# A change to a kernel

A Trainium2 kernel in Tile for eight cores. Each change is traced through the code before it is run; then its result is given, and at the end why.

## The inputs

From the reference program:

~~~python
D_MODEL = 1024
BATCH = 1
SEQ = 1024
DEPTH = 1
D_MIX = D_MODEL
SB_HEADS = 8
HEAD_DIM = 64
SB_WIDTH = SB_HEADS * HEAD_DIM
CONV_GROUPS = 8
CONV_WIDTH = D_MIX - SB_WIDTH
CONV_K = 3
SB_BLOCK = 128
N_KEYS = 128
N_EXPERTS = N_KEYS * N_KEYS
PEER_HEADS = 8
PEER_DK = 256
D_HALF = PEER_DK // 2
PEER_TOPK = 16
PEER_CHUNK = 128
EPS = 1e-6
kernel_name = "hymba_sb_conv_peer_block"
_drawn_inputs = setup_float32
def setup_float32(seed: int = 0) -> dict:
    key = jax.random.key(0)
    ks = jax.random.split(key, 14)
    f32 = jnp.float32
    nrm = lambda k, shape, s: jax.random.normal(k, shape, f32) * s
    gain = lambda k, shape: 1.0 + 0.02 * jax.random.normal(k, shape, f32)
    return {
        "x": jax.random.normal(ks[0], (BATCH, SEQ, D_MODEL), f32),
        "mix_norm_g": gain(ks[1], (DEPTH, D_MODEL)),
        "w_in": nrm(ks[2], (DEPTH, D_MODEL, 3 * SB_WIDTH + 3 * CONV_WIDTH), D_MODEL ** -0.5),
        "conv_w": nrm(ks[3], (DEPTH, CONV_K, CONV_WIDTH), 0.5),
        "conv_b": nrm(ks[4], (DEPTH, CONV_WIDTH), 0.02),
        "attn_out_g": gain(ks[5], (DEPTH, SB_WIDTH)),
        "conv_out_g": gain(ks[6], (DEPTH, CONV_WIDTH)),
        "w_out": nrm(ks[7], (DEPTH, D_MIX, D_MODEL), D_MIX ** -0.5),
        "ffn_norm_g": gain(ks[8], (DEPTH, D_MODEL)),
        "peer_wq": nrm(ks[9], (DEPTH, D_MODEL, PEER_HEADS * PEER_DK), D_MODEL ** -0.5),
        "peer_keys": nrm(ks[10], (DEPTH, 2, PEER_HEADS, N_KEYS, D_HALF), D_HALF ** -0.5),
        "peer_u": nrm(ks[11], (DEPTH, N_EXPERTS, D_MODEL), D_MODEL ** -0.5),
        "peer_v": nrm(ks[12], (DEPTH, N_EXPERTS, D_MODEL), 0.5),
        "final_norm_g": gain(ks[13], (D_MODEL,)),
    }
def setup_float32(seed=0):
    import zlib
    import numpy as np
    out = dict(_drawn_inputs(seed))
    spreads = {}
    factors = {}
    for name, (base, spread) in spreads.items():
        noise = np.random.default_rng([zlib.crc32(name.encode()), seed]).standard_normal(out[name].shape)
        drawn = base * np.exp(spread * noise) if base else spread * noise
        out[name] = __import__('jax').numpy.asarray(drawn.astype(out[name].dtype))
    for name, factor in factors.items():
        out[name] = (out[name] * factor).astype(out[name].dtype)
    return out
def setup_inputs():
    return {k: jnp.asarray(v).astype(jnp.bfloat16) for k, v in setup_float32(0).items()}
~~~

## The kernel

This version passes the check below.

~~~python
import concourse.bass as bass
from concourse import mybir
from concourse.kernels.custom_comms.mesh import tile_mesh_reducescatter_device
ACT = mybir.ActivationFunctionType
OP = mybir.AluOpType
BF = mybir.dt.bfloat16
F32 = mybir.dt.float32
I32 = mybir.dt.int32
AX = mybir.AxisListType
GROUPS = [list(range(8))]
def input_shard_spec():
    return {
        "peer_u": (None, ("core_a", "core_b", "hbm"), None),
        "peer_v": (None, ("core_a", "core_b", "hbm"), None),
    }
def kernel(tc, ins, outs):
    nc = tc.nc
    x_d = ins["x"][0]
    w_in_d = ins["w_in"][0]
    w_out_d = ins["w_out"][0]
    wq_d = ins["peer_wq"][0]
    keys_d = ins["peer_keys"][0]
    u_d = ins["peer_u"][0]
    v_d = ins["peer_v"][0]
    out_d = outs[0][0]
    pid = nc.sync.partition_id()
    def exchange(out_ap, in_ap, stream=None, **pat):
        with tc.collective(replica_groups=GROUPS, shared_outs=[out_ap], sems=1, stream=stream) as cc:
            (recv,) = cc.sems
            inc = cc.remote_dma_broadcast_einops(out_ap, in_ap, remote_sem=recv, **pat)
            cc.wait_inc(recv, inc, acquire=[out_ap])
    pers_cm = tc.sbuf_pool(name="pers", bufs=1)
    pers = pers_cm.__enter__()
    ps_cm = tc.psum_pool(name="psum", bufs=1)
    ps = ps_cm.__enter__()
    def mm_tile(shape=(128, 512), dt=F32):
        return ps.tile(list(shape), dt, name="mm", tag="mm", bufs=3)
    def ut_tile(shape=(128, 8, 128), dt=BF):
        return ps.tile(list(shape), dt, name="ut", tag="ut", bufs=2)
    def av_tile(shape=(128, 512), dt=F32):
        return ps.tile(list(shape), dt, name="av", tag="av", bufs=1)
    def w_tile(shape=(128, 512), dt=F32):
        return ps.tile(list(shape), dt, name="wps", tag="wps", bufs=2)
    def after(inst, target):
        tc.add_manual_dep(inst.ins, target.ins.name, mybir.DependencyInfo(mybir.DependencyClass.Sync, mybir.DependencyReason.DATA), reason="order")
    ut_cm = tc.sbuf_pool(name="utp", bufs=1, side="right")
    utp = ut_cm.__enter__()
    wsrc = pers.tile([128, 512], BF, name="wsrc")
    nc.vector.memset(wsrc[:], 0.0)
    negones = pers.tile([128, 128], BF, name="negones")
    nc.vector.memset(negones[:], -1.0)
    df = pers.tile([128, 128], F32, name="df")
    di = ii = pers.tile([128, 128], I32, name="ii")
    nc.gpsimd.iota(di[:], [[1, 128]], base=0, channel_multiplier=-1)
    nc.vector.tensor_copy(df[:], di[:])
    ident = pers.tile([128, 128], BF, name="ident")
    nc.vector.tensor_single_scalar(ident[:], df[:], 0.0, op=OP.is_equal)
    mhalf = pers.tile([128, 1], F32, name="mhalf")
    nc.vector.memset(mhalf[:], -0.5)
    nc.gpsimd.iota(ii[:], [[1, 128]], base=0, channel_multiplier=0)
    cmask = pers.tile([128, 128], BF, name="cmask")
    negL = pers.tile([128, 128], BF, name="negL")
    half2 = pers.tile([128, 2], BF, name="half2")
    pair = pers.tile([128, 128], F32, name="pair")
    identf = pers.tile([128, 128], F32, name="identf")
    iot = pers.tile([128, 128, 16], BF, name="iot")
    def consts_attention():
        nc.vector.tensor_single_scalar(cmask[:], df[:], 0.0, op=OP.is_gt)
        nc.vector.tensor_scalar(negL[:], df[:], 0.0, -1.0, op0=OP.is_le, op1=OP.mult)
        nc.vector.memset(half2[:], 0.0)
        nc.vector.memset(half2[0:64, 0:1], 1.0)
        nc.vector.memset(half2[64:128, 1:2], 1.0)
    def consts_iot(tmp):
        iob = tmp.tile([128, 128], BF, name="iob")
        nc.vector.tensor_copy(iob[:], ii[:])
        nc.vector.tensor_copy(iot[:], iob[:].unsqueeze(2).to_broadcast([128, 128, 16]))
    def consts_sel(tmp):
        nc.vector.memset(eps[:], 1e-6)
        pai = tmp.tile([128, 64], I32, name="pai")
        nc.gpsimd.iota(pai[:], [[0, 64]], base=0, channel_multiplier=1)
        nc.vector.tensor_scalar(pai[:], pai[:], 15, 2, op0=OP.bitwise_and, op1=OP.logical_shift_left)
        paf = tmp.tile([128, 64], F32, name="paf")
        iaf = tmp.tile([128, 64], F32, name="iaf")
        nc.vector.tensor_copy(paf[:], pai[:])
        nc.vector.tensor_copy(iaf[:], ii[:, 0:64])
        nc.vector.tensor_tensor(out=paf[:], in0=iaf[:], in1=paf[:], op=OP.subtract)
        for dq in range(4):
            nc.vector.tensor_single_scalar(sel[:, dq, :], paf[:], float(dq), op=OP.is_equal)
    def consts_pair(tmp):
        pmi = tmp.tile([64, 64], I32, name="pmi")
        nc.gpsimd.iota(pmi[:], [[0, 64]], base=0, channel_multiplier=1)
        nc.vector.tensor_single_scalar(pmi[:], pmi[:], 2, op=OP.logical_shift_right)
        pmf = tmp.tile([64, 64], F32, name="pmf")
        nc.vector.tensor_copy(pmf[:], pmi[:])
        iof = tmp.tile([64, 64], F32, name="iof")
        nc.vector.tensor_single_scalar(pmi[:], ii[0:64, 0:64], 2, op=OP.logical_shift_right)
        nc.vector.tensor_copy(iof[:], pmi[:])
        nc.vector.tensor_tensor(out=pair4[:], in0=iof[:], in1=pmf[:], op=OP.is_equal)
    def spread_gain_a(tmp):
        s4i = tmp.tile([4, 64], I32, name="s4i")
        nc.vector.tensor_single_scalar(s4i[:], ii[0:4, 0:64], 3, op=OP.bitwise_and)
        s4f = tmp.tile([4, 64], F32, name="s4f")
        nc.vector.tensor_copy(s4f[:], s4i[:])
        sel4 = tmp.tile([4, 64], BF, name="sel4")
        nc.vector.tensor_scalar(sel4[:], s4f[:], df[0:4, 0:1], 0.0, op0=OP.add, op1=OP.is_equal)
        return sel4
    def spread_gain_b(sel4):
        fgp = w_tile([64, 256])
        nc.tensor.matmul(fgp[:], lhsT=sel4[:], rhs=fraw[:], start=True, stop=True)
        nc.vector.tensor_copy(fg[:], fgp[:])
    UT = utp.tile([128, 16, 8, 128], BF, name="UT")
    xn_all = [utp.tile([128, 8, 8, 64], BF, name=f"xn_all{h}") for h in range(2)]
    xnT = [pers.tile([128, 8, 64], BF, name=f"xnT{h}") for h in range(2)]
    x1 = [pers.tile([128, 512], F32, name=f"x1_{h}") for h in range(2)]
    keysT = pers.tile([128, 16, 128], BF, name="keysT")
    fg = pers.tile([64, 256], BF, name="fg")
    sel = pers.tile([128, 4, 64], BF, name="sel")
    pair4 = pers.tile([64, 64], F32, name="pair4")
    eps = pers.tile([64, 1], F32, name="eps")
    dr_cm = tc.tile_pool(name="dram", bufs=1, space=bass.MemoryType.DRAM)
    dr = dr_cm.__enter__()
    x1d = [dr.tile([64, 1024], F32, name=f"x1d{h}") for h in range(2)]
    gT = pers.tile([128, 24], F32, name="gT")
    cT = pers.tile([128, 4], F32, name="cT")
    def rstd(ms, scale, rows):
        t = pers.tile([128, ms.shape[1]], F32, name="rs_t", tag="rs_t", bufs=4)
        r = pers.tile([128, ms.shape[1]], F32, name="rs_r", tag="rs_r", bufs=4)
        nc.vector.tensor_scalar(t[:rows], ms, scale, 1e-6, op0=OP.mult, op1=OP.add)
        nc.gpsimd.tensor_tensor(out=r[:rows], in0=t[:rows], in1=mhalf[:rows].to_broadcast([rows, ms.shape[1]]), op=OP.pow)
        return r
    mid_cm = tc.sbuf_pool(name="mid", bufs=1)
    mid = mid_cm.__enter__()
    wq = [mid.tile([128, 4, 2048], BF, name=f"wq{k}", offset=16384 * k) for k in range(2)]
    wout = mid.tile([128, 8, 1024], BF, name="wout", offset=32768)
    us_cm = tc.sbuf_pool(name="ustp", bufs=1, side="right", reuse_waits="tile")
    us = us_cm.__enter__()
    fc_cm = tc.sbuf_pool(name="frontC", bufs=1)
    fc = fc_cm.__enter__()
    fa_cm = tc.sbuf_pool(name="frontA", bufs=1)
    fa = fa_cm.__enter__()
    graw = fc.tile([24, 128], BF, name="graw")
    nc.scalar.dma_start(out=graw[0:8, :], in_=ins["mix_norm_g"][0].rearrange("(r f) -> r f", r=8))
    nc.scalar.dma_start(out=graw[8:16, :], in_=ins["ffn_norm_g"][0].rearrange("(r f) -> r f", r=8))
    nc.scalar.dma_start(out=graw[16:24, 0:64], in_=ins["attn_out_g"][0].rearrange("(r f) -> r f", r=8))
    nc.scalar.dma_start(out=graw[16:24, 64:128], in_=ins["conv_out_g"][0].rearrange("(r f) -> r f", r=8))
    fraw = fc.tile([4, 256], BF, name="fraw")
    nc.scalar.dma_start(out=fraw[:], in_=ins["final_norm_g"].rearrange("(q c) -> q c", q=4))
    craw = fc.tile([4, 128], BF, name="craw")
    nc.gpsimd.memset(craw[:], 0.0)
    xt = []
    def load_x(n):
        t = mid.tile([128, 1024], BF, name=f"xt{n}", offset=2048 * n)
        nc.sync.dma_start(out=t[:], in_=x_d[n * 128:(n + 1) * 128, :])
        xt.append(t)
    wS = fa.tile([128, 8, 3, 2, 64], BF, name="wS")
    w_in_v = w_in_d.rearrange("(c p) (s f) -> p c s f", p=128, s=6)
    def load_w(s):
        nc.sync.dma_start(out=wS[:, :, s % 3, s // 3, :], in_=w_in_v[:, :, s, bass.ds(pid * 64, 64)])
    load_x(0)
    load_x(1)
    load_w(0)
    load_w(3)
    load_x(2)
    load_x(3)
    load_w(1)
    load_w(4)
    x_own = [fc.tile([128, 512], BF, name=f"xown{h}") for h in range(2)]
    def load_own(h):
        for dh in range(2):
            nc.sync.dma_start(out=x_own[h][64 * dh:64 * dh + 64, :], in_=x_d[bass.ds(pid * 64 + 512 * h, 64), dh * 512:(dh + 1) * 512])
    load_own(1)
    load_w(2)
    load_w(5)
    nc.sync.dma_start(out=craw[0:3, 64:128], in_=ins["conv_w"][0][:, bass.ds(pid * 64, 64)])
    nc.sync.dma_start(out=craw[3:4, 64:128], in_=ins["conv_b"][:, bass.ds(pid * 64, 64)])
    selr = fa.tile([8, 4, 128], BF, name="selr")
    u_v = u_d.rearrange("(j e) d -> j e d", e=128)
    ust = []
    def load_u(j):
        t = us.tile([128, 1024], BF, name="ust", tag="ust", bufs=12)
        d = nc.sync.dma_start(out=t[:], in_=u_v[j])
        after(d, own["sent"] if j < 2 else own["qz"] if j < 3 else sqi[0])
        ust.append(t)
    load_own(0)
    def load_wout(r0, target=None):
        for part in range(2):
            d = nc.sync.dma_start(out=wout[64 * part:64 * part + 64, r0:r0 + 4], in_=w_out_d[512 * part + 64 * r0:512 * part + 64 * r0 + 256, :].rearrange("(r p) d -> p r d", p=64))
            if target:
                after(d, target)
    load_wout(0)
    kraw = us.tile([128, 2, 128], BF, name="kraw")
    wq_v = wq_d.rearrange("(c p) n -> p c n", p=128)
    def load_wq(c, target):
        after(nc.sync.dma_start(out=wq[c // 4][:, c % 4, :], in_=wq_v[:, c, :]), target)
    def load_rest():
        for two in range(2):
            after(nc.sync.dma_start(out=kraw[:, two, :], in_=keys_d[two][bass.ds(pid, 1)].rearrange("h n d -> n (h d)")), sqi[0])
        for j in range(3, 16):
            load_u(j)
    def ut_group(j, eng="v"):
        tp = ut_tile()
        for c in range(8):
            nc.tensor.transpose(tp[:, c, :], ust[j][:, c * 128:(c + 1) * 128], ident[:])
        if eng == "a":
            return nc.scalar.copy(UT[:, j], tp[:])
        return nc.vector.tensor_copy(UT[:, j], tp[:])
    def keys_group():
        tp = ut_tile([128, 2, 128])
        for k in range(2):
            nc.tensor.transpose(tp[:, k, :], kraw[:, k, :], ident[:])
        kpay = us.tile([128, 2, 128], BF, name="kpay")
        nc.vector.tensor_copy(kpay[:], tp[:])
        exchange(keysT[:].rearrange("p (r t) n -> p r t n", t=2), kpay[:], "out", repeat="R p t n -> S p R t n")
    ms_cm = tc.manual_schedule(engines={mybir.EngineType.PE, mybir.EngineType.DVE, mybir.EngineType.Activation})
    ms_cm.__enter__()
    def warm(n):
        wt = av_tile()
        for k in range(n):
            nc.tensor.matmul(wt[:], lhsT=negones[:], rhs=wsrc[:], start=True, stop=True)
    def gains():
        gps = ut_tile([128, 24])
        nc.tensor.transpose(gps[:], graw[:], ident[0:24, 0:24])
        nc.vector.tensor_copy(gT[:], gps[:])
    def conv_gains():
        gps = ut_tile([128, 4])
        nc.tensor.transpose(gps[:], craw[:], ident[0:4, 0:4])
        nc.vector.tensor_copy(cT[:], gps[:])
    g_mix, g_ffn, g_out = gT[:, 0:8], gT[:, 8:16], gT[:, 16:24]
    def table(func):
        d = pers.tile([128, 1], F32, name="tbl", tag="tbl", bufs=2)
        nc.scalar.activation(d[:], mhalf[:], func)
    def scale_w(g, cs=range(8)):
        for c in cs:
            w = wS[:, c, g]
            if c >= 5:
                nc.scalar.activation(w, w, ACT.Copy, scale=g_mix[:, c:c + 1])
            else:
                nc.vector.tensor_scalar(w, w, g_mix[:, c:c + 1], None, op0=OP.mult)
    xT = mid.tile([128, 8, 512], BF, name="xT", offset=16384)
    xa = mid.tile([128, 8, 8, 64], BF, name="xa", offset=24576)
    pj = [fc.tile([128, 1024], BF, name=f"pj{g}") for g in range(3)]
    ssq = [fa.tile([128, 4], F32, name="ss0")]
    rb = [fa.tile([128, 512], F32, name="rb0")]
    def xtr(n, eng="v"):
        tp = ut_tile()
        for c in range(8):
            nc.tensor.transpose(tp[:, c, :], xt[n][:, c * 128:(c + 1) * 128], ident[:])
        (nc.scalar.copy if eng == "a" else nc.vector.tensor_copy)(xT[:, :, n * 128:(n + 1) * 128], tp[:])
    def sqx(n, eng="a"):
        if eng == "p":
            junkp = fa.tile([128, 1024], BF, name="junkp", tag="junkp", bufs=1)
            nc.gpsimd.tensor_tensor_reduce(out=junkp[:], in0=xt[n][:], in1=xt[n][:], scale=1.0, scalar=0.0, op0=OP.mult, op1=OP.add, accum_out=ssq[n // 4][:, n % 4:n % 4 + 1])
            return
        acc = ssq[n // 4][:, n % 4:n % 4 + 1]
        if eng == "a":
            junk = fa.tile([128, 1024], BF, name="junk", tag="junk", bufs=1)
            nc.scalar.activation(junk[:], xt[n][:], ACT.Square, accum_out=acc)
        else:
            junkv = fa.tile([128, 1024], BF, name="junkv", tag="junkv", bufs=1)
            nc.vector.tensor_tensor_reduce(out=junkv[:], in0=xt[n][:], in1=xt[n][:], scale=1.0, scalar=0.0, op0=OP.mult, op1=OP.add, accum_out=acc)
    own = {}
    def own_a():
        junko = fa.tile([128, 512], BF, name="junko")
        own["ss"] = fa.tile([128, 1], F32, name="sso")
        nc.scalar.activation(junko[:], x_own[1][:], ACT.Square, accum_out=own["ss"][:])
    def own_b():
        spo = ut_tile([128, 1], F32)
        nc.tensor.matmul(spo[:], lhsT=pair[:], rhs=own["ss"][:], start=True, stop=True)
        ro = rstd(spo[:], 1.0 / 1024, 128)
        scale_w(2, (0, 1, 2))
        own["xs"] = fa.tile([128, 512], BF, name="xs")
        nc.vector.tensor_scalar(own["xs"][:], x_own[1][:], ro[:, 0:1], None, op0=OP.mult)
    def own_c():
        tp = ut_tile([128, 4, 128])
        for k in range(4):
            nc.tensor.transpose(tp[:, k, :], own["xs"][:, k * 128:(k + 1) * 128], ident[:])
        pay = fa.tile([128, 8, 64], BF, name="pay")
        own["sent"] = nc.scalar.copy(pay[:].rearrange("p (dh k) t -> p k dh t", dh=2), tp[:].rearrange("p k (dh t) -> p k dh t", dh=2))
        exchange(xa[:], pay[:], repeat="R p c t -> S p R c t")
        load_u(0)
        load_wout(4, own["sent"])
        load_u(1)
    rrow = {}
    def rows_a(th):
        rrow[th] = rstd(ssq[th][:], 1.0 / 1024, 128)
    def rows_a2(th):
        r = rrow[th]
        rhl = fa.tile([128, 8], BF, name="rhl", tag="rhl", bufs=2)
        nc.vector.tensor_copy(rhl[:, 0:4], r[:])
        nc.vector.tensor_tensor(out=rhl[:, 4:8], in0=r[:], in1=rhl[:, 0:4], op=OP.subtract)
        rrow[th] = rhl
    def rows_b(th):
        rhl = rrow[th]
        rTp = ut_tile([8, 128])
        nc.tensor.transpose(rTp[:], rhl[:], ident[:])
        rTs = fa.tile([8, 128], BF, name="rTs", tag="rTs", bufs=2)
        nc.vector.tensor_copy(rTs[:], rTp[:])
        rrow[th] = rTs
    def rows_c(th):
        rbp = w_tile()
        for k in range(4):
            nc.tensor.matmul(rbp[:, k * 128:(k + 1) * 128], lhsT=selr[:, k, :], rhs=rrow[th][:], start=True, stop=True)
        nc.scalar.copy(rb[th][:], rbp[:])
    pps = {}
    def proj_mm(th, g, hooks={}, cs=range(8), cols=None, order=None):
        if (th, g) not in pps:
            pps[th, g] = av_tile() if (th, g) == (0, 2) else mm_tile()
        p = pps[th, g]
        cols = cols or slice(0, 512)
        first, last = (order or range(8))[0], (order or range(8))[7]
        for c in (order or cs):
            if c in hooks:
                hooks[c](th)
            nc.tensor.matmul(p[:, cols], lhsT=wS[:, c, g].rearrange("p a b -> p (a b)"), rhs=xa[:, :, c, :] if th else xT[:, c, cols], start=(c == first), stop=(c == last))
    def proj_ev(th, g, part=None, half=None):
        lo, hi_ = (0, 512) if half is None else (256 * half, 256 * half + 256)
        sl = slice(th * 512 + lo, th * 512 + hi_)
        p = pps[th, g][:, lo:hi_]
        if th:
            if part == "q":
                own["qz"] = nc.vector.tensor_single_scalar(qz[0:64, sl], p[0:64], 0.125, op=OP.mult)
            elif part == "g":
                nc.vector.tensor_copy(pj[0][64:128, sl], p[64:128])
            else:
                nc.scalar.copy(pj[g][:, sl], p)
            return
        r = rb[0][:, lo:hi_]
        if part == "q":
            nc.vector.scalar_tensor_tensor(qz[0:64, sl], p[0:64], 0.125, r[0:64], op0=OP.mult, op1=OP.mult)
        elif part == "g":
            nc.vector.tensor_tensor(out=pj[0][64:128, sl], in0=p[64:128], in1=r[64:128], op=OP.mult)
        else:
            nc.vector.tensor_tensor(out=pj[g][:, sl], in0=p, in1=r, op=OP.mult)
    qz = fc.tile([128, 1024], BF, name="qz")
    nc.gpsimd.memset(qz[64:128, :], 0.0)
    vt = fc.tile([128, 8, 2, 64], BF, name="vt")
    def vtr(th):
        vps = w_tile([128, 4, 64], BF) if th else ut_tile([128, 4, 64])
        for k in range(4):
            n = 4 * th + k
            nc.tensor.transpose(vps[:, k, :], pj[2][0:64, n * 128:(n + 1) * 128], ident[0:64, 0:64])
        (nc.scalar.copy if th else nc.vector.tensor_copy)(vt[:, 4 * th:4 * th + 4], vps[:].unsqueeze(2).to_broadcast([128, 4, 2, 64]))
    consts_attention()
    nc.vector.tensor_single_scalar(identf[:], df[:], 0.0, op=OP.is_equal)
    nc.vector.tensor_copy(pair[:], identf[:])
    for po in (0, 64):
        nc.vector.tensor_copy(pair[po:po + 64, 64 - po:128 - po], identf[po:po + 64, po:po + 64])
    seltmp = fa.tile([8, 4], F32, name="seltmp")
    nc.vector.tensor_tensor(out=seltmp[:], in0=identf[0:8, 0:4], in1=identf[0:8, 4:8], op=OP.add)
    nc.vector.tensor_copy(selr[:], seltmp[:].unsqueeze(2).to_broadcast([8, 4, 128]))
    warm(8)
    xtr(0)
    sqx(0)
    xtr(1)
    sqx(1)
    gains()
    scale_w(0)
    sqx(2)
    xtr(2)
    sqx(3, "a")
    xtr(3)
    mix = [0, 5, 1, 6, 2, 7, 3, 4]
    proj_mm(0, 0, cols=slice(0, 256), order=mix)
    rows_a(0)
    scale_w(1, (5, 6, 7, 0, 1, 2, 3, 4))
    rows_a2(0)
    fb_cm = tc.sbuf_pool(name="frontB", bufs=1)
    fb = fb_cm.__enter__()
    send = fb.tile([128, 1024], BF, name="send")
    hi = slice(64, 128)
    u = fb.tile([128, 1026], BF, name="u")
    nc.vector.memset(u[hi, 0:2], 0.0)
    dg = fb.tile([128, 3, 128], BF, name="dg")
    def conv_taps():
        conv_gains()
        for k in range(3):
            nc.gpsimd.tensor_scalar(dg[hi, k, :], ident[hi, :], cT[hi, k:k + 1], None, op0=OP.mult)
    def conv_u(h):
        a, b = 512 * h, 512 * h + 512
        return (nc.gpsimd if h else nc.vector).tensor_tensor(out=u[hi, a + 2:b + 2], in0=pj[1][hi, a:b], in1=pj[2][hi, a:b], op=OP.mult)
    def conv_y(h):
        a, b = 512 * h, 512 * h + 512
        yp = w_tile()
        for k in range(3):
            nc.tensor.matmul(yp[:], lhsT=dg[hi, k, :], rhs=u[hi, a + k:b + k], start=(k == 0), stop=(k == 2))
        nc.vector.scalar_tensor_tensor(send[hi, a:b], yp[hi], cT[hi, 3:4], pj[0][hi, a:b], op0=OP.add, op1=OP.mult)
    conv_t = {}
    def conv_tap(out, k, bias):
        nc.scalar.activation(out, u[hi, 512 + k:1024 + k], ACT.Identity, scale=cT[hi, k:k + 1], bias=bias)
    def conv_a():
        y = rb[0][hi]
        t = conv_t["t"] = fa.tile([128, 1024], BF, name="junk", tag="junk", bufs=1)[:].bitcast(F32)[hi]
        conv_tap(y, 0, cT[hi, 3:4])
        conv_tap(t, 1, 0.0)
        nc.gpsimd.tensor_tensor(out=y, in0=y, in1=t, op=OP.add)
    def conv_b():
        y, t = rb[0][hi], conv_t["t"]
        conv_tap(t, 2, 0.0)
        nc.gpsimd.tensor_tensor(out=y, in0=y, in1=t, op=OP.add)
        nc.gpsimd.tensor_tensor(out=send[hi, 512:1024], in0=y, in1=pj[0][hi, 512:1024], op=OP.mult)
    kT = pj[1]
    sp, S = {}, {}
    k2 = fb.tile([128, 4, 128], BF, name="k2")
    def k2_copy(th):
        nc.sync.dma_start(out=k2[hi, 2 * th:2 * th + 2, :], in_=pj[1][0:64].rearrange("p (j two n) -> p j two n", two=2, n=128)[:, 2 * th:2 * th + 2, 1, :])
    def q2_copy():
        nc.sync.dma_start(out=qz[hi, 512:1024], in_=qz[0:64, 512:1024])
    def scores_mm(out, h, j, c0, **kw):
        cols = slice(512 * h + c0, 512 * h + 512)
        if h == 0:
            nc.tensor.matmul(out, lhsT=kT[:, j * 128:(j + 1) * 128], rhs=qz[:, cols], **kw)
        elif j % 2:
            nc.tensor.matmul(out, lhsT=k2[hi, j // 2, :], rhs=qz[hi, cols], **kw)
        else:
            nc.tensor.matmul(out, lhsT=kT[0:64, j * 128:(j + 1) * 128], rhs=qz[0:64, cols], **kw)
    def z1(h, *js):
        if h:
            for j in js:
                z_mm(h, j)
        for j in js:
            if not h:
                z_mm(h, j)
            z_one(h, j)
    zps = {}
    def z_mm(h, j):
        c0 = max(0, 128 * j - 512 * h)
        zps[h, j] = w_tile() if h == 0 and 0 < j < 3 else mm_tile()
        scores_mm(zps[h, j][:, c0:512], h, j, c0, start=True, stop=True)
    def z_one(h, j):
        nj = 4 * h + 4
        c0 = max(0, 128 * j - 512 * h)
        zp = zps[h, j]
        s_ = fb.tile([128, 512], BF, name="sp", tag="sp", bufs=8)
        nc.scalar.activation(s_[:, c0:512], zp[:, c0:512], ACT.Softplus)
        diag = j >= 4 * h
        if diag:
            nc.vector.tensor_tensor(out=s_[:, c0:c0 + 128], in0=s_[:, c0:c0 + 128], in1=cmask[:], op=OP.mult)
        sp[h, j] = (s_, c0, diag)
        if j == nj - 1:
            S[h, j - 1] = s_
        elif j > 0:
            prev = S[h, j]
            nxt = fb.tile([128, 512], BF, name="S", tag="S", bufs=6)
            e0 = c0
            if diag:
                e0 = c0 + 128
                nc.vector.tensor_copy(nxt[:, c0:e0], s_[:, c0:e0])
            if e0 < 512:
                nc.vector.tensor_tensor(out=nxt[:, e0:512], in0=prev[:, e0:512], in1=s_[:, e0:512], op=OP.add)
            S[h, j - 1] = nxt
    ats = {}
    lps = {}
    def lqk(h, *js):
        for j in js:
            c0 = sp[h, j][1]
            lps[h, j] = w_tile() if (h, j) == (0, 0) or (h and j % 2) else mm_tile()
            scores_mm(lps[h, j][:, c0:512], h, j, c0, start=True, stop=False)
    def logits(h, j):
        s_, c0, diag = sp[h, j]
        if (h, j) not in lps:
            lqk(h, j)
        lp = lps[h, j]
        if j < 4 * h + 3:
            c1 = sp[h, j + 1][1]
            nc.tensor.matmul(lp[:, c1:512], lhsT=negones[:], rhs=S[h, j][:, c1:512], start=False, stop=False)
        nc.tensor.matmul(lp[:, c0:512], lhsT=negL[:], rhs=s_[:, c0:512], start=False, stop=True)
        at = fb.tile([128, 512], BF, name="at", tag="at", bufs=6)
        nc.scalar.activation(at[:, c0:512], lp[:, c0:512], ACT.Exp)
        if diag:
            nc.vector.tensor_tensor(out=at[:, c0:c0 + 128], in0=at[:, c0:c0 + 128], in1=cmask[:], op=OP.min)
        ats[h, j] = at
    avp, avn = {}, {}
    def av(h, *js):
        for j in js:
            s_, c0, diag = sp[h, j]
            if h not in avp:
                avp[h] = av_tile()
            if h == 0:
                n = avn[h] = avn.get(h, 0) + 1
                nc.tensor.matmul(avp[h][:, c0:512], lhsT=vt[:, j].rearrange("p a b -> p (a b)"), rhs=ats[h, j][:, c0:512], start=(n == 1), stop=(n == 4))
            else:
                p = 1 - j % 2
                n = avn[p, h] = avn.get((p, h), 0) + 1
                nc.tensor.matmul(avp[h][64 * p:64 * p + 64, c0:512], lhsT=vt[:, j, 0, :], rhs=ats[h, j][:, c0:512], start=(n == 1), stop=(n == 4))
    rvs = []
    gf = fb.tile([128, 512], BF, name="gf")
    for dh in range(2):
        nc.sync.dma_start(out=gf[64 * dh:64 * dh + 64, :], in_=ins["ffn_norm_g"][0][dh * 512:(dh + 1) * 512].unsqueeze(0).to_broadcast([64, 512]))
    def exch_o(h):
        o = send[0:64, h * 512:(h + 1) * 512]
        if h:
            nc.scalar.copy(rb[0][0:64], avp[h][64:128])
            nc.vector.tensor_tensor(out=o, in0=avp[h][0:64], in1=rb[0][0:64], op=OP.add)
        else:
            nc.vector.tensor_copy(o, avp[h][0:64])
        rv = fb.tile([128, 8, 64], BF, name="rv", tag="rv", bufs=1)
        exchange(rv[:], send[:, h * 512:(h + 1) * 512], rearrange="R p (S t) -> S p R t")
        rvs.append(rv)
    sqi = []
    ogs = {}
    def ogain(h):
        rv = rvs[h]
        rg = fb.tile([128, 8, 64], BF, name="rg", tag="rg", bufs=1)
        nc.vector.tensor_tensor(out=rg[:], in0=rv[:], in1=g_out.unsqueeze(2).to_broadcast([128, 8, 64]), op=OP.mult)
        sq = fb.tile([128, 512], BF, name="at", tag="at", bufs=6)[:].rearrange("p (r t) -> p r t", r=8)
        sqi.append(nc.vector.tensor_tensor(out=sq, in0=rv[:], in1=rv[:], op=OP.mult))
        ogs[h] = rg, sq
    def oproj(h):
        rg, sq = ogs[h]
        sps = ut_tile([128, 2], F32)
        wps = [w_tile() for _ in range(2)]
        for r in range(8):
            for part in range(2):
                rows_ = slice(64 * part, 64 * part + 64)
                for dh in range(2):
                    nc.tensor.matmul(wps[part][64 * dh:64 * dh + 64, :], lhsT=rg[rows_, r, :], rhs=wout[rows_, r, dh * 512:(dh + 1) * 512], start=(r == 0), stop=(r == 7))
            if r == 1:
                for dh in range(2):
                    for r2_ in range(8):
                        nc.tensor.matmul(sps[64 * dh:64 * dh + 64], lhsT=sq[:, r2_, :], rhs=half2[:], start=(r2_ == 0), stop=(r2_ == 7))
        rr = rstd(sps[:], 1.0 / 512, 128)
        acc = x1[h]
        nc.vector.scalar_tensor_tensor(acc[:], wps[0][:], rr[:, 0:1], x_own[h][:], op0=OP.mult, op1=OP.add)
        nc.vector.scalar_tensor_tensor(acc[:], wps[1][:], rr[:, 1:2], acc[:], op0=OP.mult, op1=OP.add)
        for dh in range(2):
            nc.sync.dma_start(out=x1d[h][:, dh * 512:(dh + 1) * 512], in_=acc[64 * dh:64 * dh + 64, :])
    xnf = [fb.tile([128, 512], BF, name="xnf", tag="xnf", bufs=1) for h in range(2)]
    ss2s = {}
    def fnorm_a(h):
        acc = x1[h]
        junk2 = fa.tile([128, 1024], BF, name="junk", tag="junk", bufs=1)[:, 0:512]
        ss2 = fb.tile([128, 1], F32, name="ss2", tag="ss2", bufs=2)
        nc.scalar.activation(junk2, acc[:], ACT.Square, accum_out=ss2[:])
        ss2s[h] = ss2
    r2s = {}
    def fnorm_b(h):
        acc = x1[h]
        ss2 = ss2s[h]
        sp2 = w_tile([128, 1])
        nc.tensor.matmul(sp2[:], lhsT=pair[:], rhs=ss2[:], start=True, stop=True)
        r2s[h] = rstd(sp2[:], 1.0 / 1024, 128)
    def fnorm_c(h):
        acc, r2 = x1[h], r2s[h]
        nc.vector.scalar_tensor_tensor(xnf[h][:], acc[:], r2[:, 0:1], gf[:], op0=OP.mult, op1=OP.mult)
    def xntr(h):
        tp = w_tile([128, 4, 128], BF)
        for k in range(4):
            nc.tensor.transpose(tp[:, k, :], xnf[h][:, k * 128:(k + 1) * 128], ident[:])
        i = nc.vector.tensor_copy(xnT[h][:].rearrange("p (dh k) t -> p k dh t", dh=2), tp[:].rearrange("p k (dh t) -> p k dh t", dh=2))
        exchange(xn_all[h][:], xnT[h][:], repeat="R p c i -> S p R c i")
        return i
    def rows_b0(th):
        rows_b(th)
        own_b()
    own_a()
    table(ACT.Softplus)
    proj_mm(0, 0, cols=slice(256, 512), order=mix)
    proj_mm(0, 1, {7: rows_b0, 3: rows_c}, order=mix)
    scale_w(2, (5, 6))
    proj_mm(0, 2, cs=range(0, 2))
    own_c()
    scale_w(2, (7,))
    proj_mm(0, 2, cs=range(2, 3))
    proj_ev(0, 0, "q", 1)
    proj_ev(0, 1, None, 1)
    proj_ev(0, 0, "q", 0)
    proj_ev(0, 1, None, 0)
    scale_w(2, (3, 4))
    proj_ev(0, 0, "g")
    k2_copy(0)
    z1(0, 3, 2, 1, 0)
    conv_taps()
    proj_mm(0, 2, cs=range(3, 8))
    proj_ev(0, 2)
    conv_u(0)
    logits(0, 3)
    logits(0, 2)
    logits(0, 1)
    vtr(0)
    logits(0, 0)
    conv_y(0)
    proj_mm(1, 0, cs=range(0, 2))
    av(0, 0, 1, 2, 3)
    exch_o(0)
    proj_mm(1, 0, cs=range(2, 8))
    proj_ev(1, 0, "q")
    load_u(2)
    proj_ev(1, 0, "g")
    proj_mm(1, 1)
    proj_ev(1, 1)
    q2_copy()
    k2_copy(1)
    ut_group(0, "a")
    ogain(0)
    ut_group(1)
    oproj(0)
    load_rest()
    z1(1, 7, 6)
    ut_group(2)
    keys_group()
    fnorm_a(0)
    proj_mm(1, 2)
    proj_ev(1, 2)
    fnorm_b(0)
    fnorm_c(0)
    z1(1, 5, 4)
    ut_group(3, "a")
    z1(1, 3, 2)
    after(conv_u(1), xntr(0))
    ut_group(4, "a")
    z1(1, 1, 0)
    ut5 = ut_group(5)
    for c in range(4):
        load_wq(c, ut5)
    table(ACT.Exp)
    ut_group(6)
    lqk(1, 7, 6)
    logits(1, 7)
    logits(1, 6)
    conv_a()
    vtr(1)
    ut_group(7)
    lqk(1, 5, 4)
    logits(1, 5)
    ut_group(8)
    logits(1, 4)
    conv_b()
    ut_group(9)
    lqk(1, 3, 2)
    logits(1, 3)
    ut_group(10)
    logits(1, 2)
    ut_group(11)
    lqk(1, 1, 0)
    logits(1, 1)
    av(1, 3, 2, 7, 6)
    logits(1, 0)
    av(1, 5, 4)
    ut_group(12)
    ut_group(13)
    av(1, 1, 0)
    exch_o(1)
    ups = {}
    def up_mm(h, j):
        p = ups[h, j] = mm_tile()
        for c in range(8):
            nc.tensor.matmul(p[:], lhsT=UT[:, j, c, :], rhs=xn_all[h][:, :, c, :], start=(c == 0), stop=(c == 7))
    def up_ev(h, j):
        p = ups[h, j]
        nc.scalar.activation(G[:, j, 4 * h:4 * h + 4, :].rearrange("p q (r a) -> p r q a", r=8), p[:].rearrange("p (r q a) -> p r q a", r=8, q=4), ACT.Gelu_apprx_tanh)
    def up(h, j):
        up_mm(h, j)
        up_ev(h, j)
    up_mm(0, 0)
    ut_group(14)
    ut_group(15, "a")
    us_cm.__exit__(None, None, None)
    gp_cm = tc.sbuf_pool(name="gp", bufs=1, side="right", reuse_waits="tile")
    gp = gp_cm.__enter__()
    G = gp.tile([128, 16, 8, 128], BF, name="G")
    up_ev(0, 0)
    up(0, 1)
    ogain(1)
    consts_sel(fa)
    sel4 = spread_gain_a(fa)
    oproj(1)
    for c in range(4, 8):
        load_wq(c, sqi[1])
    fnorm_a(1)
    consts_pair(fa)
    consts_iot(fa)
    up(0, 2)
    up(0, 3)
    fnorm_b(1)
    fnorm_c(1)
    up(0, 4)
    xntr(1)
    spread_gain_b(sel4)
    up(0, 5)
    fb_cm.__exit__(None, None, None)
    fa_cm.__exit__(None, None, None)
    fc_cm.__exit__(None, None, None)
    gq_cm = tc.sbuf_pool(name="gq", bufs=1, side="right", reuse_waits="tile")
    gq = gq_cm.__enter__()
    qTt = gq.tile([128, 16, 128], BF, name="qTt")
    sc = gq.tile([128, 16, 128], F32, name="sc")
    sci = sc[:].bitcast(I32)
    def qproj(g):
        p = w_tile([128, 4, 128])
        for k in range(4):
            hc = g * 4 + k
            for h in range(2):
                for c in range(8):
                    nc.tensor.matmul(p[:, k, h * 64:(h + 1) * 64], lhsT=wq[c // 4][:, c % 4, hc * 128:(hc + 1) * 128], rhs=xnT[h][:, c, :], start=(c == 0), stop=(c == 7))
        nc.vector.tensor_copy(qTt[:, g * 4:(g + 1) * 4, :], p[:])
    def scores(g):
        p = ut_tile([128, 4, 128], F32)
        for k in range(4):
            hc = g * 4 + k
            nc.tensor.matmul(p[:, k, :], lhsT=qTt[:, hc, :], rhs=keysT[:, hc, :], start=True, stop=True)
        nc.vector.scalar_tensor_tensor(sci[:, g * 4:(g + 1) * 4, :], p[:].bitcast(I32), -128, ii[:].unsqueeze(1).to_broadcast([128, 4, 128]), op0=OP.bitwise_and, op1=OP.bitwise_or)
    qproj(0)
    for g in range(1, 4):
        qproj(g)
        scores(g - 1)
    up(0, 6)
    scores(3)
    ms_cm.__exit__(None, None, None)
    mid_cm.__exit__(None, None, None)
    late_cm = tc.sbuf_pool(name="late", bufs=1, reuse_waits="tile")
    late = late_cm.__enter__()
    V = late.tile([128, 16, 1024], BF, name="V")
    v_v = v_d.rearrange("(j e) d -> e j d", e=128)
    for j in range(0, 16, 4):
        nc.sync.dma_start(out=V[:, j:j + 4, :], in_=v_v[:, j:j + 4, :])
    wrt = [late.tile([128, 8, 16, 32], BF, name="wr", tag="wr", bufs=2) for _ in range(4)]
    rt_cm = tc.sbuf_pool(name="routing", bufs=1, reuse_waits="tile")
    rtp_ = rt_cm.__enter__()
    ws = [rtp_.tile([128, 128, 32], BF, name="ws", tag="ws", bufs=2) for _ in range(4)]
    vals = rtp_.tile([128, 16, 16], F32, name="vals")
    for hc in range(16):
        nc.vector.max(out=vals[:, hc, 0:8], in_=sc[:, hc, :])
        nc.vector.match_replace(out=sc[:, hc, :], in_to_replace=vals[:, hc, 0:8], in_values=sc[:, hc, :], imm_value=-3.0e38)
        nc.vector.max(out=vals[:, hc, 8:16], in_=sc[:, hc, :])
    vv = vals[:].rearrange("p (h two) k -> p h two k", two=2)
    vi = rtp_.tile([128, 16, 16], I32, name="vi")
    nc.vector.tensor_single_scalar(vi[:], vals[:].bitcast(I32), 127, op=OP.bitwise_and)
    viv = vi[:].rearrange("p (h two) k -> p h two k", two=2)
    i1s = rtp_.tile([128, 8, 16], I32, name="i1s")
    nc.vector.tensor_single_scalar(i1s[:], viv[:, :, 0, :], 7, op=OP.logical_shift_left)
    cand = rtp_.tile([128, 8, 16, 16], F32, name="cand")
    ci2 = sc[:].rearrange("p x n -> p (x n)").bitcast(I32)
    ci4 = ci2.rearrange("p (h a b) -> p h a b", h=8, a=16)
    off = rtp_.tile([128, 16], F32, name="off")
    nc.vector.tensor_copy(off[:], vals[:, :, 3])
    vo = rtp_.tile([128, 16, 16], F32, name="vo")
    nc.vector.tensor_tensor(out=vo[:], in0=vals[:], in1=off[:].unsqueeze(2).to_broadcast([128, 16, 16]), op=OP.subtract)
    vov = vo[:].rearrange("p (h two) k -> p h two k", two=2)
    nc.vector.tensor_single_scalar(vov[:, :, 0, :], vov[:, :, 0, :], 1.0 / 64, op=OP.add)
    B4 = [128, 8, 16, 16]
    nc.vector.tensor_tensor(out=cand[:], in0=vov[:, :, 0, :].unsqueeze(3).to_broadcast(B4), in1=vov[:, :, 1, :].unsqueeze(2).to_broadcast(B4), op=OP.add)
    nc.vector.tensor_tensor(out=ci4, in0=i1s[:].unsqueeze(3).to_broadcast(B4), in1=viv[:, :, 1, :].unsqueeze(2).to_broadcast(B4), op=OP.bitwise_or)
    cf = cand[:].rearrange("p h a b -> p (h a b)").bitcast(I32)
    nc.vector.scalar_tensor_tensor(cf, cf, -16384, ci2, op0=OP.bitwise_and, op1=OP.bitwise_or)
    best = rtp_.tile([128, 8, 16], F32, name="best")
    for hh in range(8):
        cv = cand[:, hh].rearrange("p a b -> p (a b)")
        nc.vector.max(out=best[:, hh, 0:8], in_=cv)
        nc.vector.match_replace(out=cv, in_to_replace=best[:, hh, 0:8], in_values=cv, imm_value=-3.0e38)
        nc.vector.max(out=best[:, hh, 8:16], in_=cv)
    bi = best[:].bitcast(I32)
    r1i = rtp_.tile([128, 128], I32, name="r1i")
    r2i = rtp_.tile([128, 128], I32, name="r2i")
    bif = bi.rearrange("p h k -> p (h k)")
    nc.vector.tensor_scalar(r1i[:], bif, 7, 127, op0=OP.logical_shift_right, op1=OP.bitwise_and)
    nc.vector.tensor_single_scalar(r2i[:], bif, 127, op=OP.bitwise_and)
    rt = rtp_.tile([128, 3, 128], BF, name="rt")
    nc.vector.tensor_copy(rt[:, 0, :], r1i[:])
    nc.vector.tensor_copy(rt[:, 1, :], r2i[:])
    ex = rtp_.tile([128, 8, 16], F32, name="ex")
    nc.vector.tensor_tensor(out=ex[:], in0=best[:], in1=best[:, :, 0:1].to_broadcast([128, 8, 16]), op=OP.subtract)
    th_ = rtp_.tile([128, 8, 16], F32, name="th_")
    nc.scalar.activation(th_[:], ex[:], ACT.Tanh, scale=0.5)
    nc.vector.tensor_scalar(ex[:], th_[:], -1.0, 1.0, op0=OP.mult, op1=OP.add)
    nc.vector.reciprocal(ex[:], ex[:])
    nc.vector.scalar_tensor_tensor(ex[:], th_[:], 1.0, ex[:], op0=OP.add, op1=OP.mult)
    sm = rtp_.tile([128, 8], F32, name="sm")
    nc.vector.tensor_reduce(out=sm[:], in_=ex[:], axis=AX.X, op=OP.add)
    nc.vector.reciprocal(sm[:], sm[:])
    nc.vector.tensor_tensor(out=rt[:, 2, :].rearrange("p (h k) -> p h k", h=8), in0=ex[:], in1=sm[:].unsqueeze(2).to_broadcast([128, 8, 16]), op=OP.mult)
    rtp = ut_tile([128, 3, 128])
    for k in range(3):
        nc.tensor.transpose(rtp[:, k, :], rt[:, k, :], ident[:])
    rT = rtp_.tile([128, 3, 128], BF, name="rT")
    nc.vector.tensor_copy(rT[:], rtp[:])
    wr = []
    for q in range(4):
        for t16 in range(2):
            o2 = rtp_.tile([128, 128, 16], BF, name="o2", tag="o2", bufs=2)
            o1 = rtp_.tile([128, 128, 16], BF, name="o1", tag="o1", bufs=2)
            tsl = slice(q * 32 + t16 * 16, q * 32 + t16 * 16 + 16)
            col = lambda k: rT[:, k, tsl].unsqueeze(1).to_broadcast([128, 128, 16])
            nc.vector.tensor_tensor(out=o2[:], in0=iot[:], in1=col(1), op=OP.is_equal)
            nc.vector.tensor_tensor(out=o1[:], in0=iot[:], in1=col(0), op=OP.is_equal)
            nc.vector.tensor_tensor(out=o1[:], in0=o1[:], in1=col(2), op=OP.mult)
            for t4 in range(4):
                wp = w_tile([128, 4, 128])
                for k in range(4):
                    nc.tensor.matmul(wp[:, k, :], lhsT=o2[:, :, t4 * 4 + k], rhs=o1[:, :, t4 * 4 + k], start=True, stop=True)
                tb = t16 * 16 + t4 * 4
                nc.scalar.copy(ws[q][:, :, tb:tb + 4].rearrange("p i t -> p t i"), wp[:])
        wrq = wrt[q]
        exchange(wrq[:].rearrange("p r j t -> p r (j t)"), ws[q][:].rearrange("p (s j) t -> p s (j t)", s=8), rearrange="R p S x -> S p R x")
        wr.append(wrq)
    rt_cm.__exit__(None, None, None)
    for h in range(2):
        for j in range(16):
            if h or j > 6:
                up(h, j)
    def gate(pc):
        q, o = pc // 2, (pc % 2) * 16
        g3 = G[:, :, pc, :].rearrange("p j (r a) -> p j r a", r=8)
        nc.vector.tensor_tensor(out=g3, in0=g3, in1=wr[q][:, :, :, o:o + 16].rearrange("p r j a -> p j r a"), op=OP.mult)
    for pc in range(4):
        gate(pc)
    gq_cm.__exit__(None, None, None)
    tail_cm = tc.sbuf_pool(name="tail", bufs=1, side="right", reuse_waits="tile")
    tail = tail_cm.__enter__()
    og_cm = tc.sbuf_pool(name="ogp", bufs=1, reuse_waits="tile")
    ogp = og_cm.__enter__()
    xqs = {}
    def load_x1(pc):
        h, pp = pc // 4, pc % 4
        xqs[pc] = tail.tile([64, 256], F32, name="x1q", tag="x1q", bufs=2)
        nc.sync.dma_start(out=xqs[pc][:], in_=x1d[h][16 * pp:16 * pp + 16, :].rearrange("t (q c) -> (t q) c", q=4))
    rps, pbs, stores = {}, {}, []
    def down(pc, dh, between=None):
        if dh == 0:
            pbs[pc] = tail.tile([128, 1024], BF, name="pb", tag="pb", bufs=3)
        pb = pbs[pc]
        o = 512 * dh
        if pc == 7 and dh == 1:
            for k in range(2):
                dp = mm_tile([128, 256])
                for j in range(16):
                    if k == 0 and j == 14:
                        between()
                    nc.tensor.matmul(dp[:], lhsT=G[:, j, pc, :], rhs=V[:, j, o + 256 * k:o + 256 * k + 256], start=(j == 0), stop=(j == 15))
                if k == 0:
                    nc.scalar.copy(pb[:, o:o + 256], dp[:])
                else:
                    pbs["end"] = nc.vector.tensor_copy(pb[:, o + 256:o + 512], dp[:])
            return
        dp = mm_tile()
        for j in range(16):
            if j == (12 if pc == 1 else 7) and between:
                between()
            nc.tensor.matmul(dp[:], lhsT=G[:, j, pc, :], rhs=V[:, j, o:o + 512], start=(j == 0), stop=(j == 15))
        if dh == 0:
            nc.scalar.copy(pb[:, 0:512], dp[:])
        else:
            nc.vector.tensor_copy(pb[:, 512:1024], dp[:])
    def spread(pc):
        rps[pc] = tail.tile([64, 256], BF, name="rp", tag="rp", bufs=2)
        tile_mesh_reducescatter_device(tc, rps[pc][:], pbs[pc][:], "R (S a) (q c) -> S (a q) c", {"q": 4}, replica_groups=GROUPS)
    def spread_half(pc, dh):
        if dh == 0:
            rps[pc] = tail.tile([128, 1024], BF, name="rl", tag="rl", bufs=1)
        sl = slice(512 * dh, 512 * dh + 512)
        exchange(rps[pc][:, sl], pbs[pc][:, sl], rearrange="R (S a) d -> S (R a) d")
    sss = {}
    def residual7():
        add = rps["sum"] = av_tile([64, 256])
        nc.tensor.matmul(add[:], lhsT=identf[0:64, 0:64], rhs=xqs[7][:], start=True, stop=False)
    def finish_a(pc):
        xq = xqs[pc]
        if pc == 7:
            xq = xqs[pc] = rps["sum"]
            for dq in range(4):
                nc.tensor.matmul(xq[:], lhsT=sel[:, dq, :], rhs=rps[pc][:, dq * 256:(dq + 1) * 256], start=False, stop=(dq == 3))
        else:
            nc.vector.tensor_tensor(out=xq[:], in0=rps[pc][:], in1=xq[:], op=OP.add)
        junk3 = tail.tile([64, 256], BF, name="junk3", tag="junk3", bufs=1)
        ss3 = tail.tile([64, 1], F32, name="ss3", tag="ss3", bufs=2)
        nc.scalar.activation(junk3[:], xq[:], ACT.Square, accum_out=ss3[:])
        if pc == 7:
            xg = rps["xg"] = tail.tile([64, 256], F32, name="xg")
            nc.vector.tensor_tensor(out=xg[:], in0=xq[:], in1=fg[:], op=OP.mult)
        sss[pc] = ss3
    def finish_b(pc):
        h, pp = pc // 4, pc % 4
        ss3 = sss[pc]
        sp3 = ut_tile([64, 1], F32)
        nc.tensor.matmul(sp3[:], lhsT=pair4[:], rhs=ss3[:], start=True, stop=True)
        r3 = tail.tile([64, 1], F32, name="r3", tag="r3", bufs=2)
        nc.scalar.activation(r3[:], sp3[:], ACT.Sqrt, scale=1.0 / 1024, bias=eps[:])
        nc.vector.reciprocal(r3[:], r3[:])
        ob = tail.tile([64, 256], BF, name="ob", tag="ob", bufs=2)
        if pc == 7:
            nc.vector.tensor_scalar(ob[:], rps["xg"][:], r3[:, 0:1], None, op0=OP.mult)
        else:
            nc.vector.scalar_tensor_tensor(ob[:], xqs[pc][:], r3[:, 0:1], fg[:], op0=OP.mult, op1=OP.mult)
        og = ogp.tile([64, 8, 256], BF, name="og", tag="og", bufs=2)
        halves = [slice(0, 32), slice(32, 64)] if pc == 7 else [slice(0, 64)]
        for ph in halves:
            exchange(og[ph], ob[ph], None if ph.start else "out", repeat="R p d -> S p R d")
        o_v = out_d.rearrange("(h r i) (q d) -> h i q r d", h=2, r=8, q=4)
        def store():
            return nc.sync.dma_start(out=o_v[h, 16 * pp:16 * pp + 16].rearrange("i q r d -> (i q) r d"), in_=og[:])
        if pc == 6:
            stores.append(store)
        else:
            for ph in halves:
                t0 = 16 * pp + ph.start // 4
                nc.sync.dma_start(out=o_v[h, t0:t0 + (ph.stop - ph.start) // 4].rearrange("i q r d -> (i q) r d"), in_=og[ph])
    ET = mybir.EngineType
    with tc.manual_schedule(engines={ET.PE, ET.DVE, ET.Activation}):
        load_x1(0)
        warm_r = tail.tile([64, 1], F32, name="warm_r")
        nc.scalar.activation(warm_r[:], eps[:], ACT.Sqrt)
        down(0, 0)
        down(0, 1)
        spread(0)
        for pc in range(1, 8):
            if pc in (1, 2, 3, 4):
                gate(pc + 3)
            load_x1(pc)
            down(pc, 0)
            finish_a(pc - 1)
            if pc == 7:
                spread_half(7, 0)
            down(pc, 1, lambda: finish_b(pc - 1))
            if pc == 7:
                spread_half(7, 1)
                after(stores[0](), pbs["end"])
            else:
                spread(pc)
        residual7()
        finish_a(7)
        finish_b(7)
    og_cm.__exit__(None, None, None)
    late_cm.__exit__(None, None, None)
    tail_cm.__exit__(None, None, None)
    gp_cm.__exit__(None, None, None)
    ut_cm.__exit__(None, None, None)
    ps_cm.__exit__(None, None, None)
    dr_cm.__exit__(None, None, None)
    pers_cm.__exit__(None, None, None)
~~~

## The check

Each version is built for the chip and then run in the instruction-level simulator with its race detector on. The run must end, and the outputs must be finite and agree with the reference within bounds. A version can fail by a data race, a semaphore race, a deadlock, NaN or inf, wrong values, a read of memory that it has not written, or a refusal by the build. The simulator fills memory that was never written with NaN and refuses most reads of bytes that still belong to an earlier tile. Tile gives a tile its slot at its first write; tiles of one tag take their slots in the order in which the code first writes them, while other ready work may be reordered; a deadlock over slots is found when the kernel is built.

## Change 1, to the kernel above

~~~diff
--- before.py
+++ after.py
@@ -96,18 +96,6 @@
         nc.vector.tensor_single_scalar(pmi[:], ii[0:64, 0:64], 2, op=OP.logical_shift_right)
         nc.vector.tensor_copy(iof[:], pmi[:])
         nc.vector.tensor_tensor(out=pair4[:], in0=iof[:], in1=pmf[:], op=OP.is_equal)
-    def spread_gain_a(tmp):
-        s4i = tmp.tile([4, 64], I32, name="s4i")
-        nc.vector.tensor_single_scalar(s4i[:], ii[0:4, 0:64], 3, op=OP.bitwise_and)
-        s4f = tmp.tile([4, 64], F32, name="s4f")
-        nc.vector.tensor_copy(s4f[:], s4i[:])
-        sel4 = tmp.tile([4, 64], BF, name="sel4")
-        nc.vector.tensor_scalar(sel4[:], s4f[:], df[0:4, 0:1], 0.0, op0=OP.add, op1=OP.is_equal)
-        return sel4
-    def spread_gain_b(sel4):
-        fgp = w_tile([64, 256])
-        nc.tensor.matmul(fgp[:], lhsT=sel4[:], rhs=fraw[:], start=True, stop=True)
-        nc.vector.tensor_copy(fg[:], fgp[:])
     UT = utp.tile([128, 16, 8, 128], BF, name="UT")
     xn_all = [utp.tile([128, 8, 8, 64], BF, name=f"xn_all{h}") for h in range(2)]
     xnT = [pers.tile([128, 8, 64], BF, name=f"xnT{h}") for h in range(2)]
@@ -143,8 +131,6 @@
     nc.scalar.dma_start(out=graw[8:16, :], in_=ins["ffn_norm_g"][0].rearrange("(r f) -> r f", r=8))
     nc.scalar.dma_start(out=graw[16:24, 0:64], in_=ins["attn_out_g"][0].rearrange("(r f) -> r f", r=8))
     nc.scalar.dma_start(out=graw[16:24, 64:128], in_=ins["conv_out_g"][0].rearrange("(r f) -> r f", r=8))
-    fraw = fc.tile([4, 256], BF, name="fraw")
-    nc.scalar.dma_start(out=fraw[:], in_=ins["final_norm_g"].rearrange("(q c) -> q c", q=4))
     craw = fc.tile([4, 128], BF, name="craw")
     nc.gpsimd.memset(craw[:], 0.0)
     xt = []
@@ -662,10 +648,10 @@
     up(0, 1)
     ogain(1)
     consts_sel(fa)
-    sel4 = spread_gain_a(fa)
     oproj(1)
     for c in range(4, 8):
         load_wq(c, sqi[1])
+    after(nc.sync.dma_start(out=fg[:].rearrange("(a q) c -> a q c", q=4), in_=ins["final_norm_g"].rearrange("(q c) -> q c", q=4).unsqueeze(0).to_broadcast([16, 4, 256])), sqi[1])
     fnorm_a(1)
     consts_pair(fa)
     consts_iot(fa)
@@ -675,7 +661,6 @@
     fnorm_c(1)
     up(0, 4)
     xntr(1)
-    spread_gain_b(sel4)
     up(0, 5)
     fb_cm.__exit__(None, None, None)
     fa_cm.__exit__(None, None, None)
~~~

### Trace

1. Hunks, in order.
   - Hunk 1 deletes `spread_gain_a` and `spread_gain_b`: fa tiles `s4i`, `s4f`, `sel4`, one `wps` PSUM tile `fgp`, one matmul, and the only write of `fg` so far.
   - Hunk 2 deletes the fc tile `fraw` [4,256] and its load on the scalar queue.
   - Hunk 3 deletes the call of `spread_gain_a` and adds one sync-queue DMA into `fg`, viewed as [16,4,256], from `final_norm_g` broadcast to [16,4,256], ordered after `sqi[1]`.
   - Hunk 4 deletes the call of `spread_gain_b(sel4)` between `xntr(1)` and `up(0, 5)`.

2. Names. Does anything still use `fraw`, `sel4` or the two functions? `fraw` occurred in its declaration, its load and `spread_gain_b`; `sel4` occurred in the two functions and their calls. All are deleted. `sel` (four planes, from `consts_sel`) is a different tile and stays. `ii` and `df`, which the deleted code read, keep other readers.

3. Values. What did `fg` hold before? `sel4[p, i]` is 1 where `(i & 3) + df[p, 0] == 0`. `df` is column minus partition, so `df[p,0] = -p` and the test is `i & 3 == p`. Each of the 64 output rows therefore has one 1, and row i receives `fraw[i % 4]`, the gains 256·(i%4) to 256·(i%4)+255. The new destination row is 4a+q and the source is row q of the "(q c)" view. First: a=0, q=0, row 0, gains 0..255. Middle: a=7, q=2, row 30, gains 512..767, and 30 % 4 = 2. Last: a=15, q=3, row 63, gains 768..1023. These agree. The old path passed bf16 through one product by 1 and a cast back to bf16, so the numbers are identical.

4. Shapes and dtypes. `final_norm_g` is (1024,). The rearrange gives [4,256], `unsqueeze(0)` gives [1,4,256], and the broadcast gives [16,4,256]; `fg` is BF [64,256], whose split is [16,4,256]. Both sides are bf16, so the sync queue is asked for no cast. The source repeats elements with a zero step; the Trainium skill's DMA page allows a repeated source, and the destination names every element once.

5. Is the destination pattern legal? Written as printed it is `[4·row,16], [row,4], [1,256]`, so its second dimension steps whole partitions. The Trainium skill's DMA page warns that an SBUF-side pattern whose later dimension steps partitions builds and runs but mis-addresses: the partition comes from dim 0 and later steps run along that partition's row. Taken literally, q=1 would land in partition 0 at 512 bytes past the start of `fg`, in its neighbour in `pers`, and partitions 1, 2, 3, 5 and so on would stay unwritten.

6. Is this pattern of that form once reduced? The page's example, `(k p) f -> p k f`, reverses the order of the two partition factors and cannot be collapsed. Here the split keeps the order: 4·row equals 4 times row, so `[4·row,16],[row,4]` is exactly `[row,64]`. The destination walk is rows 0,1,2,...,63, the natural order of `fg[:]`. The source walk reduces to `[0,16],[1,1024]`. Both count 65,536 elements, and each side is then described with the partition in dim 0 alone. With slowest dimensions 64 and 16, both divide by 16.

7. Does the printed code show that reduction? It does not; the lowering inside `dma_start` is left out. Nearby SBUF sides avoid a split, for instance `gf` and `x_own` loop over `dh`. So step 6 shows that a correct lowering exists, and whether it is taken remains open. If the split reached the generator unreduced, most of the rows that `finish_b` multiplies by would be unwritten. This is the main risk.

8. Ordering of the added DMA. `sqi[1]` exists: `ogain(0)` appended entry 0 and `ogain(1)`, called just above, appended entry 1. The dependency is on a DVE multiply that precedes, in program order, everything downstream. The DMAs just above it, `load_wq(c, sqi[1])` for c from 4 to 7, wait for the same instruction. The sync queue gains no wait for something behind it, so no cycle forms.

9. Readers. `fg` is read by `fg[:]` in `finish_b` and, for pc 7, in `finish_a`. Those are ordinary tile accesses and Tile places the wait on the DMA's completion. No earlier access of `fg` exists, and `pers` outlives both, so no reuse can overlap the write.

10. Removed work and its waits. `fgp` took one `wps` turn out of two slots. Without it `qproj(0)` gets the slot that `fgp` used, and later tiles shift by one. Does any code rely on the parity? `w_tile()` is called afresh every time; the only pair held together is `wps` in `oproj`, whose two tiles occupy the two slots either way and precede the deletion. The DVE copy out of `fgp` and the PE matmul vanish together, so no lone consumer is left. The matmuls of `up(0, 5)` follow `xntr(1)` directly.

11. Space. `fraw` and the three small fa tiles only free bytes, and no other tile grows. Explicit offsets exist only in `mid`, which is not altered.

12. Weighing. Values, names, ordering, slots and space hold. The riskiest access is `fg[:].rearrange("(a q) c -> a q c", q=4)`. The line that supports it is the declaration `fg = pers.tile([64, 256], BF, name="fg")`: the split is in order, so it collapses to 64 consecutive partitions. If the collapse is not made, a refusal or unwritten rows would follow. The forecast is a narrow pass.

Verdict before the run: it passes the check (chance of passing: 56 in 100).

### Result

The version read memory that it had not written, or went out of bounds.

~~~text
concourse.bass_interp.WorkerFailure: Worker process crashed during simulation: 1 (exit code 1), 2 (exit code 1), 3 (exit code 1), 4 (exit code 1), 5 (exit code 1), 6 (exit code 1), 7 (exit code 1), 8 (exit code 1)
Worker 1 raised ValueError: fg_132: access pattern [[1024, 16], [1, 1024]] at element offset 0, with 2-byte elements, spans bytes [0, 2048) of each partition, counted from the tensor's first byte there, but the tensor's bytes there are [0, 512). On trn2 a run past the end does not wrap into the next partition: it lands on whatever is allocated after the tensor in the same one. Keep the access inside the tensor, or allocate one tensor that covers the whole range
(The other workers' errors are in this exception's `raised`, and on stderr.)
~~~

## Trying a fix

Steps 5 and 7 found it. The message's `[[1024, 16], [1, 1024]]` on `fg` has q and c merged: four 512-byte rows become bytes [0, 2048) of one partition, against `fg`'s [0, 512). Each destination must be a plain partition slice; the other printed `dma_start` calls split no SBUF partitions.

~~~diff
--- before.py
+++ after.py
@@ -652,5 +652,6 @@
     for c in range(4, 8):
         load_wq(c, sqi[1])
-    after(nc.sync.dma_start(out=fg[:].rearrange("(a q) c -> a q c", q=4), in_=ins["final_norm_g"].rearrange("(q c) -> q c", q=4).unsqueeze(0).to_broadcast([16, 4, 256])), sqi[1])
+    for a in range(16):
+        after(nc.sync.dma_start(out=fg[4 * a:4 * a + 4, :], in_=ins["final_norm_g"].rearrange("(q c) -> q c", q=4)), sqi[1])
     fnorm_a(1)
     consts_pair(fa)
~~~

Each of 16 DMAs writes partitions 4a to 4a+3, one 512-byte row each, from the same [4, 256] view that the deleted `fraw` load used. Together they write rows 0 to 63 once, and row i gets gain row i % 4. No space is added. The new risk is that the readers of `fg` now depend on sixteen DMAs instead of one; Tile places those waits, as it does for the several loads of `wS`, so a pass is likely. Chance of passing: 91 in 100.

The patched version passed the check.

The run confirms that `fg` is in bounds and the outputs agree with the reference; it was not run on a chip. The patch cures the fault: each destination is a plain slice of four partitions, and the sixteen together write all 64 rows. It gives up the single broadcast DMA for sixteen small ones, all still ordered after `sqi[1]`. The matmul, `fraw` and `sel4` stay removed. No other printed place needs mending.

## Why change 1 failed

The rule is the one that step 5 took from the Trainium skill's DMA page: the partition comes from dim 0 alone, and later steps run on inside that partition. A chip would go wrong too, in the neighbouring bytes and in the rows left unwritten. Before the change, `nc.vector.tensor_copy(fg[:], fgp[:])` wrote `fg` unsplit, with the spreading done by the matmul with `sel4`. Not run on a chip.

The trace in hindsight. Step 5 had the fault: partition steps in a later dim, data at 512 bytes past the start of `fg`, rows left unwritten. Step 6 then argued it away: "4·row equals 4 times row, so `[4·row,16],[row,4]` is exactly `[row,64]`". That identity holds in flat indexing, the very reading that the rule given in step 5 says the chip does not use. Step 6 assumed that merging, if any, would join a with q. It did not test the other pair: q with c is just as contiguous, 4 × 256 = 1024, and merging those gives the run past the row.

Step 7 left the choice open, yet step 12 let it end in a pass; its alternative, "a refusal or unwritten rows", was the right one: the simulator refused the access. Step 12's "the split is in order, so it collapses to 64 consecutive partitions" is false for the same reason as step 6: the declaration of `fg` does not bring that merge about. The page's rule with the printed shape [64, 256] was enough. Step 6's closing line about slowest dimensions 64 and 16 falls with it. Its "Both count 65,536 elements" is a miscount: each side has 16 × 1024 = 16,384 elements.

Steps 2, 8, 10 and 11 agree with the patched version, which keeps the intended row mapping and the same `sqi[1]` ordering. Step 3's "The new destination row is 4a+q" and step 9's "no reuse can overlap the write" hold for the patched version only: in the failing one the write starts at rows 0, 4, ..., 60 alone and runs past `fg` in each of them.

To carry over. When a `dma_start`'s SBUF side has a pattern of several dims, from a `rearrange` that splits the partition axis or built by hand, take partitions from dim 0 only and check that all later dims together stay within one row's bytes (the DMA page exempts a destination walked through a DGE shape register). That the split is in row order does not excuse it.
